# A change to a kernel

A Trainium2 kernel in raw Bass. Each change is traced through the code before it is run; then its result is given, and at the end why.

## The inputs

From the reference program:

~~~python
D_MODEL = 1024
BATCH = 1
SEQ = 256
DEPTH = 2
GRID_W = 64
CTX_LEN = 256
EPS = 1e-6
A_HEADS = 4
A_HEAD_DIM = 128
A_WIDTH = A_HEADS * A_HEAD_DIM
SHORT_CONV_W = 5
DELTA_CHUNK = 64
B_Q_HEADS = 8
B_KV_HEADS = 2
B_HEAD_DIM = 64
B_GROUP = B_Q_HEADS // B_KV_HEADS
B_WIDTH = B_Q_HEADS * B_HEAD_DIM
B_KV_WIDTH = B_KV_HEADS * B_HEAD_DIM
ROPE_AXIS_PAIRS = B_HEAD_DIM // 4
ROPE_THETA = 10000.0
Q_BLOCK = 128
OFF_Z_A = 3 * A_WIDTH
OFF_BA_A = OFF_Z_A + A_WIDTH
OFF_Q_B = OFF_BA_A + 4 * A_HEADS
OFF_K_B = OFF_Q_B + B_WIDTH
OFF_V_B = OFF_K_B + B_KV_WIDTH
HYB_IN_WIDTH = OFF_V_B + B_KV_WIDTH
MIX_WIDTH = A_WIDTH + B_WIDTH
CONF_WIDTH = D_MODEL
CONF_KERNEL = 31
FFN_HIDDEN = ((8 * D_MODEL + 3 * 256 - 1) // (3 * 256)) * 256
N_EVEN = (DEPTH + 1) // 2
N_ODD = DEPTH // 2
F32 = jnp.float32
DEPTH_2 = 4
N_MIXERS = 3
ALPHA = (2.0 * DEPTH_2) ** 0.25
BETA = (8.0 * DEPTH_2) ** -0.25
LN_EPS = 1e-5
HEAD_NORM_EPS = 1e-6
HGRN_EXPAND = 128
HGRN_DK = HGRN_EXPAND
def setup_inputs(seed=0):
    out = dict(first_inputs(seed))
    for name, value in second_inputs(seed + 1).items():
        if name != "x":
            out[name + "_2"] = value
    return out
def setup_inputs(seed=0):
    import zlib
    import numpy as np
    out = dict(_drawn_inputs(seed))
    spreads = {}
    factors = {'g_ffn_post': 2.836,
     'hyb_out_norm': 3.832,
     'hyb_q_norm': 8.0,
     'hyb_k_norm': 8.0,
     'conf_b_in': 8.0,
     'conf_dw_b': 5.493,
     'conf_ln_g': 3.162,
     'conf_ln_b': 8.0,
     'conf_b_out': 5.935,
     'hgrn_norm_w_2': 8.0,
     'hgrn_lb_logits_2': 6.299,
     'mlstm_norm_w_2': 8.0,
     's5_a_re_2': 64.0,
     's5_a_im_2': 63.272,
     's5_log_dt_2': 64.0,
     's5_b_re_2': 64.0,
     's5_b_im_2': 64.0,
     's5_c_re_2': 64.0,
     's5_c_im_2': 64.0}
    for name, (base, spread) in spreads.items():
        noise = np.random.default_rng([zlib.crc32(name.encode()), seed]).standard_normal(out[name].shape)
        drawn = base * np.exp(spread * noise) if base else spread * noise
        out[name] = __import__('jax').numpy.asarray(drawn.astype(out[name].dtype))
    for name, factor in factors.items():
        out[name] = (out[name] * factor).astype(out[name].dtype)
    return out
~~~

## The kernel

This version passes the check below. Parts that the changes do not touch are left out, as marked.

~~~python
from contextlib import ExitStack
import numpy as np
import concourse.bass as bass
from concourse import mybir
F32 = mybir.dt.float32
F32R = mybir.dt.float32r
U32 = mybir.dt.uint32
ALU = mybir.AluOpType
ACT = mybir.ActivationFunctionType
AXX = mybir.AxisListType.X
P = 128
D = 1024
KC = D // P
T = 256
# ... lines 15 to 17 left out
COND = 6 * D // P
SLAB = 2048
SLAB_TILES = SLAB // P
RING = 5
SPLITS = 2
# ... lines 23 to 43 left out
ALPHA = 8.0 ** 0.25
# ... lines 45 to 78 left out
class Signal:
    def __init__(self, sem):
        self.sem, self.count = sem, 0
    def events(self, n):
        first = self.count + 1
        self.count += n
        return [(self.sem, first + i) for i in range(n)]
# ... lines 86 to 90 left out
    def link(self, ins):
        self.count += 1
        ins.then_inc(self.sem, 1)
        self.eng.wait_ge(self.sem, self.count)
# ... lines 95 to 101 left out
        self.ap, self.before, self.full, self.free = ap, before, full, free
class Weights:
    def __init__(self, ring, parts, loaded, used, rounded, split):
        self.ring, self.parts, self.loaded, self.used = ring, parts, loaded, used
        self.rounded, self.split_done = rounded, split
# ... lines 107 to 113 stand in the diff
            self.split_slabs += range(first, first + n)
        self.count += n
        return first
    def next(self, pe):
# ... lines 118 to 120 left out
        if i in self.split_slabs:
            s = self.split_slabs.index(i)
            pe.wait_ge(self.split_done, s + 1)
            return self.parts[:, s % SPLITS, 0, :], self.parts[:, s % SPLITS, 1, :]
        pe.wait_ge(self.loaded[i % RING], 16 * (i // RING + 1))
        return self.ring[:, i % RING, :],
    def free(self, i):
# ... lines 128 to 144 stand in the diff
            s = self.split_to
            i = self.split_slabs[s]
            for half in range(2):
                cols = slice(half * SLAB // 2, (half + 1) * SLAB // 2)
                dve.wait_ge(self.rounded, 2 * s + half + 1)
                ins = dve.tensor_tensor(self.parts[:, s % SPLITS, 1, cols], self.ring[:, i % RING, cols],
                                        self.parts[:, s % SPLITS, 0, cols].bitcast(F32), ALU.subtract)
            ins.then_inc(self.split_done, 1)
            self.split_to += 1
    def matmul(self, pe, *args, **kw):
        mm = pe.matmul(*args, **kw)
        if self.release:
            mm.then_inc(self.used, 1)
            self.release = False
        return mm
    def product(self, pe, out, w, x, start, stop):
# ... lines 161 to 164 left out
class Core:
    def __init__(self, nc, ctx, vec_dram, const_dram):
# ... lines 167 to 175 left out
        self.h = sb("residual", [P, KC, T])
# ... lines 177 to 182 left out
        with nc.sbuf_tensor("work", [P, self.work_n], F32) as work:
            self.work = work
        self.x_parts = sb("input_parts", [P, 2, KC, T], F32R)
# ... lines 186 to 191 left out
        self.loaded = [sem(f"slab_loaded{i}") for i in range(RING)]
        self.used = sem("slab_used")
# ... lines 194 to 200 left out
        self.jobs = 0
        self.counters = {}
        self.sem = sem
        self.weights = Weights(self.ring, weight_parts, self.loaded, self.used, sem("slab_rounded"),
                               sem("slab_split"))
        self.vec_dram, self.const_dram = vec_dram, const_dram
        self.root_free = None
        self.h_ready = None
    def counter(self, name):
        if name not in self.counters:
            self.counters[name] = Signal(self.sem(name))
        return self.counters[name]
    def job(self, free=None):
        b = self.jobs % BANKS
        self.jobs += 1
        job = Job(self.psum[:, b, :], self.last_free[b], self.bank_full[b].event(),
                  free or self.bank_free[b].event())
        self.last_free[b] = job.free
        return job
# ... lines 220 to 222 left out
        job = Job(self.psum[:, b, :], self.last_free[b], None, free)
# ... lines 224 to 227 left out
    def v(self, name, i=0, n=1, rows=P):
        at = VEC_AT[name][0] + i
        return self.vec[0:rows, at:at + n]
# ... lines 231 to 245 left out
def over_chunks(ap, n):
    return ap.unsqueeze(1).broadcast_to([ap.shape[0], n, ap.shape[1]])
# ... lines 248 to 273 left out
        self.k.h_ready = [(self.k.consts_loaded, 64)] * KC
        self.k.parts_ready = None
# ... lines 276 to 302 left out
def add_bias(k, dve, layer, first, n):
    bias = k.v("b_mod", layer * COND + first, n).unsqueeze(2).broadcast_to([P, n, 2])
    return dve.tensor_tensor(k.mods[layer][:, first:first + n, :],
                             mod_columns(k, layer, first, n).rearrange("p (n c) -> p n c", c=2), bias, ALU.add)
def gain(k, dve, layer, i, part, name, cond, add):
# ... lines 308 to 320 left out
        self.jobs = [k.job(e) for e in self.taken]
# ... lines 322 to 335 left out
        for j, job in enumerate(self.jobs):
# ... lines 337 to 345 left out
        for j, job in enumerate(self.jobs):
# ... lines 347 to 359 left out
class BackgroundModulation:
# ... lines 361 to 363 left out
        self.full = core.counter("background_row").events(len(self.work))
# ... lines 365 to 370 left out
        core.background = self
# ... lines 372 to 377 left out
    def fill(self, pe, pieces, last=None):
        k = self.k
        last = len(self.work) if last is None else last
        while pieces and self.at < 2 * last:
            i, half = divmod(self.at, 2)
# ... lines 383 to 396 left out
    def take(self, act, pieces, last=None):
# ... lines 398 to 413 left out
def root_inverse(act, chain, out, sums, eps, free=None):
# ... lines 415 to 420 left out
    return act.activation(out, out, ACT.Exp, scale=-0.5)
# ... lines 422 to 425 left out
def split_normed(k, dve, out, parts, x, gain, shift, hi_ready, ready, out_ready=None):
# ... lines 427 to 437 left out
    def __init__(self, core, x, x_ready, out, gain, shift, split=False, sq_at=AT_SQ):
        self.x, self.x_ready, self.out, self.gain, self.shift = x, x_ready, out, gain, shift
        self.split, self.sq_at = split, sq_at
# ... lines 441 to 443 left out
        self.sq = k.area(self.sq_at, KC, T)
        self.rs = k.area(AT_RS, T)
        self.squared = k.counter("squared").events(KC)
        self.job = k.job()
        self.root = k.counter("root_ready").event()
        self.next_slab = k.weights.count
# ... lines 450 to 490 left out
class OutProjection(Stage):
    def __init__(self, core, x, x_ready, chunks, rms_gain=None, bias=None, ln=None, glu=False, split=False):
        self.x, self.x_ready, self.chunks = x if isinstance(x, tuple) else (x,), x_ready, chunks
        self.split = split
        self.rms_gain, self.bias, self.ln, self.glu = rms_gain, bias, ln, glu
# ... lines 496 to 499 left out
        self.sq = k.area(AT_SQ, KC, T)
        self.rs = k.area(AT_RS, T)
        self.gate = k.area(AT_RS, 2, T)
        self.y_ready = k.counter("y_ready_act" if self.ln is None else "y_ready").events(KC)
# ... lines 504 to 515 left out
        self.root = k.counter("root_ready").event()
        slabs = (2 if self.glu else 1) * self.chunks * KC // SLAB_TILES
        self.slab0 = k.weights.reserve(slabs, len(self.x) == 2)
        self.next_slab = k.weights.count
        self.last_slab = [self.slab0 + (j + 1) * slabs // len(self.out_jobs) - 1 +
                          (1 if (j + 1) * slabs % len(self.out_jobs) else 0) for j in range(len(self.out_jobs))]
        self.h_new = k.counter("residual_ready").events(KC)
# ... lines 523 to 529 left out
        k.h_ready = self.h_new
# ... lines 531 to 549 left out
        for j, job in enumerate(self.out_jobs):
# ... lines 551 to 567 left out
    def scalar(self, act):
# ... lines 569 to 606 left out
        if self.split:
            act.wait_ge(*self.scaled)
            gain, shift = (k.v(n, self.ln * KC, KC) for n in ("ln_g", "ln_b"))
            round_normed(act, self.parts[0], self.y, gain, shift, self.hi_ready)
    def vector(self, dve):
        k = self.k
        if self.ln is None:
# ... lines 614 to 621 left out
            if self.split:
                for c in range(KC):
                    dve.wait_ge(*self.hi_ready[c])
                    dve.tensor_tensor(self.parts[1][:, c, :], k.h[:, c, :], self.parts[0][:, c, :].bitcast(F32),
                                      ALU.subtract).then_inc(self.parts_ready[c][0], 1)
                dve.wait_ge(*self.parts_ready[-1])
            return
        if self.glu:
            for c, job in enumerate(self.out_jobs):
                k.weights.split_through(dve, self.last_slab[c] + 1)
                dve.wait_ge(*self.gated[c])
                dve.tensor_tensor(self.y[:, c, :], job.ap[:, 0:T], self.gate[:, c % 2, :], ALU.mult)\
                   .then_inc(self.gate_used[c][0], 1)
                dve.wait_ge(*self.gate_used[c])
                dve.scalar_tensor_tensor(self.y[:, c, :], k.h[:, c, :], ALPHA, self.y[:, c, :], ALU.mult, ALU.add)\
                   .then_inc(self.y_ready[c][0], 1)
        else:
            for j, job in enumerate(self.out_jobs):
                k.weights.split_through(dve, self.last_slab[j] + 1)
                dve.wait_ge(*job.full)
                for t in range(2):
                    c = 2 * j + t
                    dve.scalar_tensor_tensor(self.y[:, c, :], k.h[:, c, :], ALPHA, job.ap[:, t * T:(t + 1) * T],
                                             ALU.mult, ALU.add).then_inc(self.y_ready[c][0], 1)
        dve.wait_ge(*self.sum_job.full)
        dve.tensor_copy(self.rs, self.sum_job.ap[:, 0:T]).then_inc(self.sum_job.free[0], 1)
        dve.wait_ge(*self.sum_job.free)
        dve.tensor_tensor(self.y, self.y, over_chunks(self.rs, KC), ALU.subtract).then_inc(self.centred[0], 1)
        dve.wait_ge(*self.root)
        gain, shift = (k.v(n, self.ln * KC, KC) for n in ("ln_g", "ln_b"))
        if self.split:
            dve.tensor_tensor(self.y, self.y, over_chunks(self.rs, KC), ALU.mult).then_inc(self.scaled[0], 1)
            dve.wait_ge(*self.scaled)
# ... lines 655 to 657 left out
        for c in range(KC):
            dve.tensor_scalar(k.h[:, c, :], self.y[:, c, :], gain[:, c:c + 1], shift[:, c:c + 1],
                              ALU.mult, ALU.add).then_inc(self.h_new[c][0], 1)
        dve.wait_ge(*self.h_new[-1])
LATE = 4
EXP_LN = "natural_log_exp_and_others"
class NormedProjection(Stage):
    def __init__(self, core, x, x_ready, chunks, ln, glu=False, split=False):
        self.x, self.x_ready, self.chunks = x if isinstance(x, tuple) else (x,), x_ready, chunks
        self.ln, self.glu, self.split = ln, glu, split
        super().__init__(core)
    def setup(self):
        k = self.k
        self.y, self.sq = k.area(AT_Y, KC, T), k.area(AT_SQ, KC, T)
        self.rs, self.mean_sq = k.area(AT_RS, T), k.area(AT_RS + T, T)
        self.gate = k.area(AT_RS, 2, T)
        self.late_sum, self.shift = k.area(AT_HID, T), k.area(AT_HID + T, T)
        self.h_old = k.h_ready
        self.groups = [(c,) for c in range(KC)] if self.glu else [(0, 1), (2, 3), (4, 5), (6,), (7,)]
# ... lines 677 to 684 stand in the diff
            self.gated = k.counter("out_gate").events(KC)
            self.gate_used = k.counter("out_gate_used").events(KC)
        slabs = (2 if self.glu else 1) * self.chunks * KC // SLAB_TILES
        self.slab0 = k.weights.reserve(slabs, len(self.x) == 2)
        self.next_slab = k.weights.count
        per = (2 if self.glu else 1) * self.chunks
        self.last_slab = [self.slab0 + -(-per * (g[-1] + 1) // SLAB_TILES) - 1 for g in self.groups]
        self.out_jobs = []
        for g in self.groups:
            c = g[-1]
# ... lines 695 to 703 stand in the diff
            self.parts_ready = k.counter("normed_ready").events(KC)
            k.parts_ready = self.parts_ready
        k.h_ready = self.h_new
        self.root_free, k.root_free = k.root_free, self.h_new[-1]
    def columns(self, pe, out, n, pause=None):
        k = self.k
        for c in range(self.chunks):
# ... lines 711 to 719 left out
            if n == 0:
                pe.wait_ge(*self.x_ready[c])
# ... lines 722 to 725 left out
    def early_sums(self, pe):
        k = self.k
        begin(pe, self.mean_job)
        pe.wait_ge(*self.sum_ready)
        pe.matmul(self.mean_job.ap[:, 0:T], k.c("mean"), self.late_sum, start=True, stop=False)
        begin(pe, self.var_job)
        pe.wait_ge(*self.sq_ready)
        pe.matmul(self.var_job.ap[:, 0:T], k.c("mean"), self.sq[:, 0, :], start=True, stop=False)
    def tensor(self, pe):
        k = self.k
        for g, job in zip(self.groups, self.out_jobs):
            begin(pe, job)
            for i, c in enumerate(g):
# ... lines 739 to 746 left out
                if c == LATE:
                    begin(pe, self.shift_job)
                    pe.wait_ge(*self.shift_sum)
                    pe.matmul(self.shift_job.ap[:, 0:T], k.c("mean"), self.sq[:, 0, :], start=True, stop=True)                      .then_inc(self.shift_job.full[0], 1)
        pe.wait_ge(*self.y_late[-1])
        pe.matmul(self.mean_job.ap[:, 0:T], k.c("mean"), self.y[:, KC - 1, :], start=False, stop=True)          .then_inc(self.mean_job.full[0], 1)
        pe.wait_ge(*self.squared[-1])
        pe.matmul(self.var_job.ap[:, 0:T], k.c("mean"), self.sq[:, KC - 1, :], start=False, stop=True)          .then_inc(self.var_job.full[0], 1)
    def square(self, act, i, first, n):
        act.wait_ge(*(self.moved if first == 0 else self.y_late[first + n - 1 - LATE]))
# ... lines 757 to 808 stand in the diff
            if g[0] == KC - 2:
                chain.link(dve.tensor_tensor(self.late_sum, y[:, 4, :], y[:, 5, :], add))
                dve.wait_ge(*self.squared[1])
# ... lines 812 to 828 stand in the diff
                    dve.wait_ge(*job.full)
                if c >= LATE:
# ... lines 831 to 837 stand in the diff
                dve.tensor_tensor(sq[:, 0, :], sq[:, 0, :], sq[:, 1, :], add).then_inc(self.shift_sum[0], 1)
            if g[0] == KC - 2:
# ... lines 840 to 882 stand in the diff
        super().__init__(core)
    def setup(self):
        k = self.k
        self.hid = k.area(AT_HID_NEW, 2, T)
        self.parts = k.hid_parts[:, 0], k.hid_parts[:, 1]
        self.slab0 = k.weights.reserve(FC, True)
# ... lines 889 to 892 left out
        self.jobs = [k.job(self.whole[0])]
        self.up_job = k.claim(self.whole[0])
        self.jobs += [k.job(free) for free in self.whole[1:]]
    def tensor(self, pe):
        k = self.k
        for j, job in enumerate(self.jobs):
# ... lines 899 to 904 left out
            if j == 0:
                begin(pe, self.up_job)
                for c in range(KC):
                    pe.wait_ge(*self.x_ready[c])
# ... lines 909 to 916 left out
        for j, job in enumerate(self.jobs):
# ... lines 918 to 922 left out
    def vector(self, dve):
        for j, job in enumerate(self.jobs):
# ... lines 925 to 931 left out
            dve.tensor_tensor(lo, hid, hi.bitcast(F32), ALU.subtract).then_inc(self.ready[j][0], 1)
# ... lines 933 to 937 left out
SPLIT_MIXERS = ("hgrn0", "hgrn1", "mlstm")
# ... lines 939 to 965 left out
class HybridProjection(Stage):
# ... lines 967 to 987 left out
        self.jobs = [k.job(free) for free in self.taken]
# ... lines 989 to 997 left out
        self.squared = k.counter("head_squared").events(len(self.heads))
# ... lines 999 to 1004 left out
        self.rs = [k.area(at, x.shape[1]) for at, (x, _, _) in zip(starts, self.heads)]
        self.batches = [(range(0, 8), k.area(0, starts[8])), (range(8, 13), k.area(starts[8], starts[13] - starts[8]))]
        self.root_exp = k.counter("head_root").events(2)
        self.sq = k.area(starts[-1], 2, T2)
# ... lines 1009 to 1016 left out
        for job, name in zip(self.gate_jobs, ("hyb_beta_w", "hyb_g_w")):
# ... lines 1018 to 1022 left out
        for n, (job, (_, tokens, _)) in enumerate(zip(self.jobs, self.chunks)):
# ... lines 1024 to 1044 left out
    def scalar(self, act):
# ... lines 1046 to 1058 left out
        k.act.link(act.activation(self.g_abs, self.g_abs, ACT.Exp, scale=-1.0))
        act.activation(self.g_abs, self.g_abs, ACT.Ln, bias=k.eps[0:8, 2:3]).then_inc(self.gate_exp[0], 1)
# ... lines 1061 to 1065 left out
        for n, (job, (x, tokens, kind)) in enumerate(zip(self.jobs, self.chunks)):
# ... lines 1067 to 1079 left out
        for i, (x, _, scale) in enumerate(self.heads):
# ... lines 1081 to 1089 left out
            act.activation(self.rs[i], self.sum_jobs[i].ap[:, 0:n], ACT.Ln, bias=k.eps[:, 0:1],
                           scale=scale).then_inc(self.log_ready[i][0], 1)
# ... lines 1092 to 1095 left out
    def vector(self, dve):
        k = self.k
        chain = k.dve
# ... lines 1099 to 1124 left out
        for i, (x, _, _) in enumerate(self.heads):
            n = x.shape[1]
            dve.wait_ge(*self.root_exp[0 if i < 8 else 1])
            gain = (P ** -0.5 if i < 4 else 1.0) if i < 8 else k.v("hyb_q_norm" if i < 12 else "hyb_k_norm")
# ... lines 1129 to 1141 left out
class HybridAttention(Stage):
# ... lines 1143 to 1167 left out
    def tensor(self, pe):
# ... lines 1169 to 1175 left out
        for u in range(len(self.units) + 1):
            if u < len(self.units):
                j, half, t = self.units[u]
# ... lines 1179 to 1201 left out
    def scalar(self, act):
# ... lines 1203 to 1206 left out
        for u in range(len(self.units) + 1):
            if u < len(self.units):
# ... lines 1209 to 1211 left out
                act.activation(self.probs[:, u % 2, :], self.score_jobs[u].ap[:, :], ACT.Exp,
                               bias=k.cols[:, 1, u:u + 1], scale=0.125, accum_out=k.cols[:, 2, u:u + 1])\
# ... lines 1214 to 1225 left out
    def vector(self, dve):
        k = self.k
        for u in range(len(self.units) + 1):
# ... lines 1229 to 1237 left out
            if u >= 2 and u % 2 == 0:
                m = u // 2 - 1
                j, half, _ = self.units[u - 1]
# ... lines 1241 to 1248 left out
        self.job = k.job(self.turned)
# ... lines 1250 to 1286 left out
class Delta(Stage):
# ... lines 1288 to 1312 left out
        self.x_ready = k.counter("inverse_x").events(4 * len(LEVELS))
# ... lines 1314 to 1354 left out
        for i, (job, src) in enumerate(zip(self.tok_jobs, (self.kf, self.kf, self.vf, self.vf))):
# ... lines 1356 to 1457 left out
        for i, job in enumerate(self.tok_jobs):
# ... lines 1459 to 1493 left out
    def vector(self, dve):
        k, s, chain = self.k, self.seq, self.k.dve
# ... lines 1496 to 1551 left out
        for g, (d, t) in enumerate(self.groups):
            last = (P - 1) * (1 - d)
# ... lines 1554 to 1615 left out
        self.squared = k.counter("readout_squared").events(TT)
        self.o = k.area(H_K, TT, A_HEADS, P)
        self.sq = k.area(H_V, TT, A_HEADS, P)
        self.jobs = k.take(TT)
        self.root = k.counter("readout_root").events(TT)
# ... lines 1621 to 1676 left out
DVE_TAPS = CONV_C - PE_TAPS
class ConformerIn(Stage):
    def __init__(self, core, x, x_ready):
        self.x, self.x_ready = x, x_ready
# ... lines 1681 to 1685 left out
        self.gate = k.area(F_G, 2, T)
# ... lines 1687 to 1691 left out
        self.gated = k.counter("conf_gate").events(KC)
        self.ready = k.counter("conf_u").events(KC)
        self.conv_ready = k.counter("convolved").events(KC)
        self.jobs, self.tap_jobs = [], []
# ... lines 1696 to 1725 left out
    def make_taps(self, act, c):
# ... lines 1727 to 1729 left out
        for i in range(PE_TAPS):
            ins = act.activation(self.taps[:, c % 2, i, :], k.c("ident"), ACT.Identity,
                                 scale=k.v("conf_dw_w", (DVE_TAPS + i) * KC + c))
        ins.then_inc(self.taps_ready[c][0], 1)
    def scalar(self, act):
        k = self.k
        self.make_taps(act, 0)
        for j, job in enumerate(self.jobs):
# ... lines 1738 to 1740 left out
            act.activation(self.gate[:, j % 2, :], job.ap[:, T:2 * T], ACT.Sigmoid,
                           bias=k.v("conf_b_in", KC + j)).then_inc(self.gated[j][0], 1)
# ... lines 1743 to 1774 left out
class ConformerNorm(Stage):
    def __init__(self, core, x, x_ready):
        self.x, self.x_ready = x, x_ready
# ... lines 1778 to 1780 left out
        self.sq, self.rs = k.area(AT_SQ, KC, T), k.area(AT_RS, T)
        self.mean_job = k.job()
        self.var_job = k.job()
        self.centred = k.counter("centred").event()
        self.squared = k.counter("squared").events(KC)
        self.root = k.counter("root_ready").event()
        self.scaled = k.counter("norm_scaled").event()
# ... lines 1788 to 1790 left out
        for job, src, ready in ((self.mean_job, self.x, self.x_ready), (self.var_job, self.sq, self.squared)):
# ... lines 1792 to 1796 left out
    def scalar(self, act):
# ... lines 1798 to 1805 left out
        for c in range(KC):
            act.activation(self.x[:, c, :], self.x[:, c, :], ACT.Silu, bias=k.v("conf_ln_b", c),
                           scale=k.v("conf_ln_g", c)).then_inc(self.ready[c][0], 1)
# ... lines 1809 to 1817 left out
def conformer(k):
# ... lines 1819 to 1822 left out
    return [pre, conv, norm, OutProjection(k, conv.conv, norm.ready, KC, rms_gain=k.coef[:, 2, :],
                                           bias=k.v("conf_b_out", 0, KC))]
# ... lines 1825 to 1833 left out
def project_columns(k, pe, x, x_ready, jobs):
    for j, job in enumerate(jobs):
        begin(pe, job)
        slab = [s.rearrange("p (k c) -> p k c", k=KC) for s in k.weights.next(pe)]
        for half in range(2):
            for c in range(KC):
                if j == 0:
                    pe.wait_ge(*x_ready[c])
                mm = k.weights.product(pe, job.ap[:, half * T:(half + 1) * T],
                                       [s[:, c, half * P:(half + 1) * P] for s in slab],
                                       [part[:, c, :] for part in x], c == 0, c == KC - 1)
        mm.then_inc(job.full[0], 1)
def project_tokens(k, pe, x, jobs):
    for job in jobs:
# ... lines 1848 to 1857 left out
class HgrnIn(Stage):
# ... lines 1859 to 1863 left out
        self.x_ready = k.parts_ready
        self.slab0 = k.weights.reserve(16, True)
# ... lines 1866 to 1872 left out
        self.jobs = [k.job(e) for e in self.q_ready + self.f_taken + self.v_ready + self.g_ready]
# ... lines 1874 to 1885 left out
    def tensor(self, pe):
        k = self.k
        x = k.x_parts[:, 0], k.x_parts[:, 1]
        project_columns(k, pe, x, self.x_ready, self.jobs[0:8])
        project_tokens(k, pe, x, self.jobs[8:12])
        project_columns(k, pe, x, self.x_ready, self.jobs[12:16])
    def scalar(self, act):
# ... lines 1893 to 1898 stand in the diff
            act.wait_ge(*self.bound_sums)
            act.activation(self.small[:, 56:72], self.small[:, 56:72], ACT.Ln).then_inc(self.bound_log[0], 1)
        for j in range(4):
            round_to(j + 1)
# ... lines 1903 to 1910 left out
        k.act.link(act.activation(self.kk, self.raw, ACT.Sigmoid, scale=-1.0))
        round_to(9)
        k.act.link(act.activation(self.soft, self.raw, ACT.Abs))
        k.act.link(act.activation(self.soft, self.soft, ACT.Exp, scale=-1.0))
        round_to(10)
        act.activation(self.soft, self.soft, ACT.Ln, bias=k.eps[:, 2:3]).then_inc(self.log1p[0], 1)
        round_to(11)
        if self.layer:
# ... lines 1919 to 1922 left out
            act.activation(self.soft, self.soft, ACT.Ln, bias=k.eps[:, 2:3]).then_inc(self.log_sum[0], 1)
# ... lines 1924 to 1928 left out
        for j in range(4):
            round_to(12 + j + 1)
            act.wait_ge(*self.jobs[12 + j].full)
            act.activation(self.g[:, 2 * j:2 * j + 2, :], pair(self.jobs[12 + j]), ACT.Silu)\
# ... lines 1933 to 1938 stand in the diff
            most, rest = s[:, 72:80], s[:, 80:88]
            chain.link(dve.tensor_tensor(rest, logits[1], logits[2], ALU.max))
            chain.link(dve.tensor_tensor(rest, rest, logits[3], ALU.max))
# ... lines 1942 to 1959 left out
            dve.tensor_tensor(s[:, 112:120], rest, most, ALU.subtract).then_inc(self.bound[0], 1)
            dve.wait_ge(*self.bound)
        def split_to(n):
# ... lines 1963 to 1992 left out
class HgrnAttention(Stage):
# ... lines 1994 to 2016 left out
    def tensor(self, pe):
        k = self.k
        q, kk = self.src.q, self.src.kk
        for l, b in enumerate(H_LEVELS):
# ... lines 2021 to 2030 left out
            for j, job in enumerate(self.jobs[l]):
# ... lines 2032 to 2034 left out
                for i in range(4):
                    h = 4 * (j // 2) + i
                    left, right = (e, e) if b else (kk, q)
# ... lines 2038 to 2079 left out
    def vector(self, dve):
# ... lines 2081 to 2085 left out
        def halves(ap, b):
# ... lines 2087 to 2112 left out
        rs = self.e[:, 0, :].rearrange("p (c t) -> p c t", t=T)
        gain = k.v("hgrn_norm_w", 1 if self.src.layer else 0)
        for j in range(4):
            dve.wait_ge(*self.root[j])
# ... lines 2117 to 2121 left out
    def take(self, dve, l):
# ... lines 2123 to 2126 left out
        for j, job in enumerate(self.jobs[l]):
            dve.wait_ge(*job.full)
            data = job.ap[:, :].rearrange("p (h c) -> p h c", c=P)
# ... lines 2130 to 2153 left out
L_DEN = L_DT + 2 * 3 * P
L_EN = L_DEN + 2 * T
L_SQ = M_K
L_ROWS = M_B
class MlstmIn(Stage):
    def setup(self):
        k = self.k
        self.x_ready = k.parts_ready
        self.slab0 = k.weights.reserve(12, True)
        self.qk, self.v, self.o = k.area(M_Q, KC, T), k.area(M_V, TT, D), k.area(M_G, KC, T)
        self.pad = k.area(L_PAD, KC, T + CONV_M - 1)
        self.rows = k.area(L_ROWS, 8, T)
        self.gate_taken = k.counter("mlstm_gate_taken").events(2)
        self.gate_jobs = [k.job(e) for e in self.gate_taken]
        self.qk_taken = k.counter("mixer_q").events(4)
# ... lines 2169 to 2174 left out
        self.log1p = k.counter("log1p_ready").event()
        self.rows_ready = k.counter("mlstm_rows").event()
        self.a_taken = k.counter("mlstm_a_columns").event()
        self.a_job = k.job(self.a_taken)
    def tensor(self, pe):
        k = self.k
        for job, name in zip(self.gate_jobs, ("mlstm_i_w", "mlstm_f_w")):
            begin(pe, job)
            w = k.v(name, 0, KC * 8).rearrange("p (k c) -> p k c", k=KC)
            for c in range(KC):
                pe.wait_ge(*self.x_ready[c])
                mm = pe.matmul(job.ap[0:8, 0:T], w[:, c, :], k.h[:, c, :], start=(c == 0), stop=(c == KC - 1))
            mm.then_inc(job.full[0], 1)
        x = k.x_parts[:, 0], k.x_parts[:, 1]
        project_columns(k, pe, x, self.x_ready, self.jobs[0:4])
        project_tokens(k, pe, x, self.jobs[4:8])
        project_columns(k, pe, x, self.x_ready, self.jobs[8:12])
        begin(pe, self.a_job)
        pe.wait_ge(*self.rows_ready)
        for t in range(TT):
            mm = pe.transpose(self.a_job.ap[:, t * 8:t * 8 + 8], self.rows[0:8, 1, t * P:(t + 1) * P],
                              k.c("ident", 0, 8, rows=8))
        mm.then_inc(self.a_job.full[0], 1)
    def scalar(self, act):
# ... lines 2199 to 2210 left out
        act.activation(r[0:8, 3, :], r[0:8, 3, :], ACT.Ln, bias=k.eps[0:8, 2:3]).then_inc(self.log1p[0], 1)
# ... lines 2212 to 2224 left out
        for j in range(4):
            k.weights.round_through(act, self.slab0 + 8 + j + 1)
            act.wait_ge(*self.jobs[8 + j].full)
            act.activation(self.o[:, 2 * j:2 * j + 2, :], pair(self.jobs[8 + j]), ACT.Sigmoid)\
               .then_inc(self.o_ready[j][0], 1)
    def vector(self, dve):
        k, chain, r = self.k, self.k.dve, self.rows
        for e in self.x_ready:
            dve.wait_ge(*e)
        dve.memset(self.pad[:, :, 0:3], 0.0).then_inc(self.edge[0], 1)
        dve.wait_ge(*self.log1p)
        chain.link(dve.tensor_scalar(r[0:8, 2, :], r[0:8, 2, :], 0.0, None, ALU.min))
        chain.link(dve.tensor_tensor(r[0:8, 2, :], r[0:8, 2, :], r[0:8, 3, :], ALU.subtract))
        chain.link(dve.tensor_tensor_scan(r[0:8, 4, :], k.eps[0:8, 2:3].broadcast_to([8, T]), r[0:8, 2, :], 0.0, ALU.mult, ALU.add))
        chain.link(dve.tensor_tensor(r[0:8, 1, :], r[0:8, 0, :], r[0:8, 4, :], ALU.subtract))
        chain.link(dve.tensor_tensor_scan(r[0:8, 5, :], r[0:8, 1, :], r[0:8, 1, :], 0.0, ALU.max, ALU.max))
        dve.scalar_tensor_tensor(r[0:8, 6, :], r[0:8, 4, :], -1.0, r[0:8, 5, :], ALU.mult, ALU.subtract)\
# ... lines 2242 to 2259 left out
class MlstmAttention(Stage):
# ... lines 2261 to 2288 left out
    def tensor(self, pe):
# ... lines 2290 to 2293 left out
        for h in range(HEADS + 1):
# ... lines 2295 to 2307 left out
            if h >= 1:
# ... lines 2309 to 2312 left out
                for i in range(2):
                    for t in range(2):
                        left = k.c("ones") if i else src.v[:, t, w * P:(w + 1) * P]
# ... lines 2316 to 2655 left out
def parts(k, which):
    out = [Start(k)]
    a = k.area(AT_A, KC, T)
    for name, follower in zip(which, list(which[1:]) + [None]):
# ... lines 2660 to 2666 left out
        elif name.startswith("ffn_rms"):
            pre = PreNorm(k, k.h[:, :, :], k.h_ready, k.area(AT_Y, KC, T), k.coef[:, 3, :], k.mod[:, 3 * KC:4 * KC, 0],
                          split=True)
# ... lines 2670 to 2856 left out
~~~

## The check

Each version is built for the chip and then run in the instruction-level simulator with its race detector on. The run must end, and the outputs must be finite and agree with the reference within bounds. A version can fail by a data race, a semaphore race, a deadlock, NaN or inf, wrong values, a read of memory that it has not written, or a refusal by the build. The simulator fills memory that was never written with NaN and refuses most reads of bytes that still belong to an earlier tile. The race detector takes semaphore waits and drains, with what follows from them, as order. Queue order serves between TensorE's matmuls and transposes, except in the row-tile case below; on another engine it does not order a compute instruction's write after an earlier compute instruction's read, whatever the distance. It also counts as data races, when nothing orders them, two engines on one PSUM bank and 32-partition quadrant, reads included; two matmuls from different row tiles of one tiling mode into one bank and quadrant; and two Pool instructions in which different Q7 cores both read or both write the same 16 partitions, the cores being counted from each operand's start partition. A wait on an engine's compute instruction covers its earlier compute instructions. Most reads of SBUF or PSUM bytes last written under another tensor's name are refused, padding included.

## Change 1, to the kernel above

~~~diff
--- before.py
+++ after.py
@@ -107,7 +107,7 @@
         self.at, self.release = 0, False
         self.split_slabs = []
         self.count = 0
-        self.rounded_to = self.split_to = 0
+        self.rounded_to = self.split_to = self.half_at = 0
     def reserve(self, n, split):
         first = self.count
         if split:
@@ -128,17 +128,21 @@
         if i in self.split_slabs:
             return self.split_done, self.split_slabs.index(i) + 1
         return self.used, i + 1
-    def round_through(self, act, last):
+    def round_through(self, act, last, halves=2, left=None):
         while self.rounded_to < len(self.split_slabs) and self.split_slabs[self.rounded_to] <= last:
             s = self.rounded_to
             i = self.split_slabs[s]
-            act.wait_ge(self.loaded[i % RING], 16 * (i // RING + 1))
-            if s >= SPLITS:
-                act.wait_ge(self.used, self.split_slabs[s - SPLITS] + 1)
-            for half in range(2):
+            if self.half_at == 0:
+                act.wait_ge(self.loaded[i % RING], 16 * (i // RING + 1))
+                if s >= SPLITS:
+                    act.wait_ge(*(left or (self.used, self.split_slabs[s - SPLITS] + 1)))
+            for half in range(self.half_at, halves):
                 cols = slice(half * SLAB // 2, (half + 1) * SLAB // 2)
                 act.activation(self.parts[:, s % SPLITS, 0, cols], self.ring[:, i % RING, cols], ACT.Identity)\
                    .then_inc(self.rounded, 1)
+            self.half_at = halves % 2
+            if halves == 1:
+                return
             self.rounded_to += 1
     def split_through(self, dve, last):
         while self.split_to < len(self.split_slabs) and self.split_slabs[self.split_to] <= last:
@@ -677,8 +681,8 @@
         self.y_ready = k.counter("y_ready").events(LATE)
         self.y_late = k.counter("y_late").events(KC - LATE)
         self.squared = k.counter("y_squared").events(4)
-        (self.shift_sum, self.moved, self.sum_ready, self.sq_ready, self.mean_copied,
-         self.var_taken) = k.counter("norm_sums").events(6)
+        (self.shift_sum, self.moved, self.sum_ready, self.sq_ready,
+         self.var_taken) = k.counter("norm_sums").events(5)
         self.shifted, self.mean_squared = k.counter("norm_sums_act").events(2)
         self.root = k.counter("root_ready").event()
         if self.glu:
@@ -695,9 +699,9 @@
             self.out_jobs.append(k.job(self.gate_used[c] if self.glu else (self.y_ready + self.y_late)[c]))
             if LATE in g:
                 self.shift_job = k.job(self.shifted)
-        self.mean_job, self.var_job = k.job(self.mean_copied), k.job(self.var_taken)
         self.scaled = k.counter("y_scaled").events(KC)
-        self.h_new = k.counter("residual_ready").events(2) + k.counter("residual_ready_act").events(KC - 2)
+        self.mean_job, self.var_job = k.job(self.scaled[-1]), k.job(self.var_taken)
+        self.h_new = k.counter("residual_ready_act").events(KC)
         if self.split:
             self.hi_ready = k.counter("input_rounded").events(KC)
             self.parts = k.x_parts[:, 0], k.x_parts[:, 1]
@@ -757,52 +761,73 @@
         act.activation(self.sq[:, first:first + n, :], self.y[:, first:first + n, :], ACT.Square)           .then_inc(self.squared[i][0], 1)
     def scalar(self, act):
         k = self.k
+        early = len(self.x) == 1 and self.split
         for g, job, last in zip(self.groups, self.out_jobs, self.last_slab):
             if g[0] == KC - 1:
                 self.square(act, 2, 6, 1)
             k.weights.round_through(act, last + 1)
+            if g[0] == KC - 1:
+                if early:
+                    k.weights.round_through(act, self.next_slab + 1)
+                if not self.glu:
+                    act.preload_act_table_set(EXP_LN)
             if self.glu:
                 act.wait_ge(*job.full)
                 if g[0] >= 2:
                     act.wait_ge(*self.gate_used[g[0] - 2])
-                act.activation(self.gate[:, g[0] % 2, :], job.ap[:, T:2 * T], ACT.Sigmoid)                   .then_inc(self.gated[g[0]][0], 1)
+                act.activation(self.gate[:, g[0] % 2, :], job.ap[:, T:2 * T], ACT.Sigmoid)\
+                   .then_inc(self.gated[g[0]][0], 1)
             if g[0] == LATE:
                 act.wait_ge(*self.shift_job.full)
-                act.activation(self.shift, self.shift_job.ap[:, 0:T], ACT.Copy, scale=-2.0)                   .then_inc(self.shifted[0], 1)
+                act.activation(self.shift, self.shift_job.ap[:, 0:T], ACT.Copy, scale=-2.0)\
+                   .then_inc(self.shifted[0], 1)
             if g[0] == KC - 2:
                 self.square(act, 0, 0, 4)
                 self.square(act, 1, 4, 2)
-        act.preload_act_table_set(EXP_LN)
-        if len(self.x) == 1 and self.split:
-            k.weights.round_through(act, self.next_slab + 1)
         self.square(act, 3, 7, 1)
-        act.wait_ge(*self.mean_copied)
-        act.activation(self.mean_sq, self.late_sum, ACT.Square).then_inc(self.mean_squared[0], 1)
+        if self.glu:
+            act.preload_act_table_set(EXP_LN)
+        act.wait_ge(*self.mean_job.full)
+        act.activation(self.mean_sq, self.mean_job.ap[:, 0:T], ACT.Square).then_inc(self.mean_squared[0], 1)
+        if not early and self.split:
+            k.weights.round_through(act, self.next_slab + 1, halves=1, left=self.out_jobs[-1].full)
         act.wait_ge(*self.var_taken)
         k.act.link(act.activation(self.rs, self.rs, ACT.Ln, bias=k.eps[:, 1:2]))
         act.activation(self.rs, self.rs, ACT.Exp, scale=-0.5).then_inc(self.root[0], 1)
-        gain, shift = (k.v(n, self.ln * KC, KC) for n in ("ln_g", "ln_b"))
+        shift = k.v("ln_b", self.ln * KC, KC)
+        def residual(c):
+            act.wait_ge(*self.scaled[c])
+            act.activation(k.h[:, c, :], self.y[:, c, :], ACT.Identity, bias=shift[:, c:c + 1])\
+               .then_inc(self.h_new[c][0], 1)
+        if not self.split:
+            for c in range(KC):
+                residual(c)
+            k.weights.round_through(act, self.next_slab)
+            return
         for c in range(KC):
             act.wait_ge(*self.scaled[c])
-            if self.split:
-                act.activation(self.parts[0][:, c, :], self.y[:, c, :], ACT.Identity, scale=gain[:, c:c + 1],
-                               bias=shift[:, c:c + 1]).then_inc(self.hi_ready[c][0], 1)
-            if c >= 2:
-                act.activation(k.h[:, c, :], self.y[:, c, :], ACT.Identity, scale=gain[:, c:c + 1],
-                               bias=shift[:, c:c + 1]).then_inc(self.h_new[c][0], 1)
-        if not self.split:
-            k.weights.round_through(act, self.next_slab)
+            act.activation(self.parts[0][:, c, :], self.y[:, c, :], ACT.Identity, bias=shift[:, c:c + 1])\
+               .then_inc(self.hi_ready[c][0], 1)
+        if not early:
+            k.weights.round_through(act, self.next_slab + 1)
+        for c in range(KC):
+            residual(c)
     def vector(self, dve):
         k, chain = self.k, self.k.dve
         add, mult, subtract = ALU.add, ALU.mult, ALU.subtract
         y, sq = self.y, self.sq
+        early = len(self.x) == 1 and self.split
         for e in self.h_old:
             dve.wait_ge(*e)
         for g, job, last in zip(self.groups, self.out_jobs, self.last_slab):
+            if g[0] == KC - 1:
+                dve.wait_ge(*self.squared[2])
+                dve.tensor_tensor(sq[:, 0, :], sq[:, 0, :], sq[:, 6, :], add).then_inc(self.sq_ready[0], 1)
             k.weights.split_through(dve, last + 1)
             if g[0] == LATE:
                 dve.wait_ge(*self.shifted)
-                dve.tensor_tensor(y[:, 0:4, :], y[:, 0:4, :], over_chunks(self.shift, 4), add)                   .then_inc(self.moved[0], 1)
+                dve.tensor_tensor(y[:, 0:4, :], y[:, 0:4, :], over_chunks(self.shift, 4), add)\
+                   .then_inc(self.moved[0], 1)
                 for c in range(LATE, KC):
                     ins = dve.scalar_tensor_tensor(y[:, c, :], k.h[:, c, :], ALPHA, self.shift, mult, add)
                 chain.link(ins)
@@ -812,17 +837,15 @@
                 chain.link(dve.tensor_tensor(sq[:, 0:2, :], sq[:, 0:2, :], sq[:, 2:4, :], add))
                 chain.link(dve.tensor_tensor(sq[:, 0:2, :], sq[:, 0:2, :], sq[:, 4:6, :], add))
                 chain.link(dve.tensor_tensor(sq[:, 0, :], sq[:, 0, :], sq[:, 1, :], add))
-            if g[0] == KC - 1:
-                dve.wait_ge(*self.squared[2])
-                dve.tensor_tensor(sq[:, 0, :], sq[:, 0, :], sq[:, 6, :], add).then_inc(self.sq_ready[0], 1)
-                if len(self.x) == 1 and self.split:
-                    k.weights.split_through(dve, self.next_slab + 1)
+            if g[0] == KC - 1 and early:
+                k.weights.split_through(dve, self.next_slab + 1)
             for i, c in enumerate(g):
                 data = job.ap[:, i * T:(i + 1) * T]
                 if self.glu:
                     dve.wait_ge(*self.gated[c])
                     product = sq[:, c, :] if c >= LATE else y[:, c, :]
-                    dve.tensor_tensor(product, job.ap[:, 0:T], self.gate[:, c % 2, :], mult)                       .then_inc(self.gate_used[c][0], 1)
+                    dve.tensor_tensor(product, job.ap[:, 0:T], self.gate[:, c % 2, :], mult)\
+                       .then_inc(self.gate_used[c][0], 1)
                     dve.wait_ge(*self.gate_used[c])
                     data = product
                 else:
@@ -831,7 +854,8 @@
                     dve.tensor_tensor(y[:, c, :], y[:, c, :], data, add).then_inc(self.y_late[c - LATE][0], 1)
                     dve.wait_ge(*self.y_late[c - LATE])
                 else:
-                    dve.scalar_tensor_tensor(y[:, c, :], k.h[:, c, :], ALPHA, data, mult, add)                       .then_inc(self.y_ready[c][0], 1)
+                    dve.scalar_tensor_tensor(y[:, c, :], k.h[:, c, :], ALPHA, data, mult, add)\
+                       .then_inc(self.y_ready[c][0], 1)
             if g[-1] == LATE - 1:
                 dve.wait_ge(*self.y_ready[-1])
                 chain.link(dve.tensor_tensor(sq[:, 0:2, :], y[:, 0:2, :], y[:, 2:4, :], add))
@@ -840,43 +864,43 @@
                 dve.tensor_tensor(self.late_sum, self.late_sum, y[:, 6, :], add).then_inc(self.sum_ready[0], 1)
         if self.root_free:
             dve.wait_ge(*self.root_free)
-        dve.wait_ge(*self.mean_job.full)
-        dve.tensor_copy(self.late_sum, self.mean_job.ap[:, 0:T]).then_inc(self.mean_copied[0], 1)
-        dve.wait_ge(*self.mean_copied)
-        def centre(first):
-            return dve.tensor_tensor(y[:, first:first + 2, :], y[:, first:first + 2, :],
-                                     over_chunks(self.late_sum, 2), subtract)
-        centre(0)
-        chain.link(centre(2))
         dve.wait_ge(*self.var_job.full)
         dve.wait_ge(*self.mean_squared)
         dve.tensor_tensor(self.rs, self.var_job.ap[:, 0:T], self.mean_sq, subtract).then_inc(self.var_taken[0], 1)
-        dve.wait_ge(*self.root)
         gain, shift = (k.v(n, self.ln * KC, KC) for n in ("ln_g", "ln_b"))
-        def lower(c):
+        def centre(first):
+            return dve.tensor_tensor(y[:, first:first + 2, :], y[:, first:first + 2, :],
+                                     over_chunks(self.mean_job.ap[:, 0:T], 2), subtract)
+        def scale(first):
+            for c in (first, first + 1):
+                dve.scalar_tensor_tensor(y[:, c, :], y[:, c, :], gain[:, c:c + 1], self.rs, mult, mult)\
+                   .then_inc(self.scaled[c][0], 1)
+        def lower(first):
             if not self.split:
                 return
-            dve.wait_ge(*self.hi_ready[c])
-            dve.wait_ge(*self.h_new[c])
-            dve.tensor_tensor(self.parts[1][:, c, :], k.h[:, c, :], self.parts[0][:, c, :].bitcast(F32), subtract)               .then_inc(self.parts_ready[c][0], 1)
-        for c in range(2):
-            dve.tensor_tensor(y[:, c, :], y[:, c, :], self.rs, mult).then_inc(self.scaled[c][0], 1)
-        for c in range(2):
-            dve.wait_ge(*self.scaled[c])
-            dve.tensor_scalar(k.h[:, c, :], y[:, c, :], gain[:, c:c + 1], shift[:, c:c + 1], mult, add)               .then_inc(self.h_new[c][0], 1)
-        for c in range(2, KC, 2):
-            if c >= LATE:
-                chain.link(centre(c))
-            dve.tensor_tensor(y[:, c, :], y[:, c, :], self.rs, mult).then_inc(self.scaled[c][0], 1)
-            dve.tensor_tensor(y[:, c + 1, :], y[:, c + 1, :], self.rs, mult).then_inc(self.scaled[c + 1][0], 1)
-            lower(c - 2)
-            lower(c - 1)
-        lower(KC - 2)
-        lower(KC - 1)
-        for e in self.h_new:
-            dve.wait_ge(*e)
+            for c in (first, first + 1):
+                dve.wait_ge(*self.hi_ready[c])
+                dve.scalar_tensor_tensor(self.parts[1][:, c, :], y[:, c, :], shift[:, c:c + 1],
+                                         self.parts[0][:, c, :].bitcast(F32), add, subtract)\
+                   .then_inc(self.parts_ready[c][0], 1)
+        centre(0)
+        chain.link(centre(2))
+        dve.wait_ge(*self.root)
+        scale(0)
+        scale(2)
+        lower(0)
+        chain.link(centre(4))
+        scale(4)
+        lower(2)
+        chain.link(centre(6))
+        scale(6)
+        lower(4)
+        lower(6)
         if self.split:
             dve.wait_ge(*self.parts_ready[-1])
+            k.weights.split_through(dve, self.next_slab + 1)
+        for e in self.scaled:
+            dve.wait_ge(*e)
 class GateUp(Stage):
     def __init__(self, core, x, x_ready):
         self.x, self.x_ready = x, x_ready
@@ -1893,6 +1917,7 @@
         k = self.k
         def round_to(n):
             k.weights.round_through(act, self.slab0 + n)
+        round_to(1)
         if self.layer:
             act.wait_ge(*self.bound_shift)
             act.activation(self.small[:, 0:56], self.small[:, 0:56], ACT.Exp).then_inc(self.bound_exp[0], 1)
@@ -1933,6 +1958,7 @@
                .then_inc(self.g_ready[j][0], 1)
     def vector(self, dve):
         k, chain = self.k, self.k.dve
+        k.weights.split_through(dve, self.slab0 + 1)
         s = self.small
         logits = [k.v("lb_logits", i * KC, KC) for i in range(4)]
         if self.layer:
~~~

### Trace

1. The diff, hunk by hunk.
   - `Weights`: adds `half_at`. `round_through` gains `halves` and `left`, and touches `parts`, `rounded`, `loaded` and `used`.
   - `setup`: drops `mean_copied`. The mean bank's free event becomes `scaled[-1]`, and `h_new` is eight events of `residual_ready_act`.
   - `scalar`: moves the table preload and the rounding. `mean_sq` reads the PSUM bank `mean_job`. All eight chunks of `k.h` are written by ScalarE, last.
   - `vector`, first part: `sq_ready` moves ahead of `split_through`.
   - `vector`, tail: `centre` reads PSUM, `scale` folds in the gain, and `lower` reads `y` and `shift` instead of `k.h`. The waits on `h_new` go; waits on `scaled` and a `split_through` come.
   - `HgrnIn`: one early round and one early split.

2. Half rounding. Take next_slab = i with split index s.
   - The call with `halves=1` waits on `loaded` and on `left`, then runs `range(0, 1)`. `rounded` becomes 2s+1, `half_at` becomes 1, and it returns with `rounded_to` still s.
   - The later call skips the waits and runs `range(1, 2)`. `rounded` becomes 2s+2, `half_at` becomes 0 and `rounded_to` becomes s+1.
   - VectorE's `wait_ge(self.rounded, 2 * s + half + 1)` sees both values.
   - Does `left` release the right slot? `out_jobs[-1].full` follows every slab of this stage, slab i-2 included. The count closes.

3. PSUM bank of the mean. ScalarE waits on `mean_job.full`, reads the bank and increments `mean_squared`. VectorE waits on `var_job.full` and `mean_squared` before its first `centre`, so the two engines' reads of that bank are ordered. The bank is handed on at `scaled[-1]`, which comes after `chain.link(centre(6))`. Each `centre` has one SBUF and one PSUM tensor input, within the Trainium skill's PSUM rule of at most one PSUM tensor input to VectorE. Closed.

4. `y` and `rs`.
   - `chain.link(centre(2))` also covers `centre(0)`. `scale` follows `root`, so `rs` is complete.
   - `scaled` rises 1 to 8 in chunk order. ScalarE reads `y[c]` only after `scaled[c]`.
   - `lower` reads `y[c]` after `hi_ready[c]`, which ScalarE raised after its wait on `scaled[c]`; the read after write closes transitively.
   - Earlier readers of y[7] are TensorE's mean matmul and ScalarE's square; both precede `var_job.full`.
   - `mean_sq` shares the gate's second half. In the GLU case the wait on `y_late[3]` in `square(act, 3, 7, 1)` follows the last gate read.

5. `sq_ready` moved up. It waits on `squared[2]`, which ScalarE raises before its `round_through` in the same group. The addition's input `sq[:, 0]` was linked in group KC-2. No cycle appears.

6. Who relied on the removed `dve.wait_ge(*self.h_new[c])` in `lower`? Formerly `parts_ready[c]` implied that `k.h[:, c, :]` had been written, because `lower` waited for it and read it. Now `parts_ready[c]` implies only `y[c]` scaled and both input parts written.
   - `HgrnIn.tensor` reads `k.x_parts`, so it is served.
   - `MlstmIn` sets `self.x_ready = k.parts_ready`. Its gate loop does `pe.wait_ge(*self.x_ready[c])` and then `pe.matmul(job.ap[0:8, 0:T], w[:, c, :], k.h[:, c, :], ...)`. That operand is `k.h`, not the parts.
   - No printed wait on `h_ready` stands before that matmul, and the diff leaves it unchanged.

7. When is `k.h` written? "mlstm" is in `SPLIT_MIXERS`, so its predecessor has `split` set. With a two-part input (the feed-forward's `hid_parts`), `early` is false. ScalarE then runs the eight `hi_ready` writes, then `round_through(act, self.next_slab + 1)`, and only then `residual(0)` to `residual(7)`.
   - Chunk 0: VectorE's `lower(0)` follows `hi_ready[0]` and `hi_ready[1]` and raises `parts_ready[0]`. TensorE may issue the first gate matmul then, with `k.h[:, 0]` still holding the previous residual.
   - Chunk 7: `parts_ready[7]` follows `hi_ready[7]`, also ahead of `residual(0)`.

8. Is this unordered, or ordered the wrong way? The round covers slab i and slab i+1. For slab i+1 the wait is `(self.used, self.split_slabs[s - SPLITS] + 1)`, which is `used >= i`, since this stage's slabs are split and lie directly before.
   - `free` returns `self.used, i + 1` for a slab i that is not split, and `matmul` increments once whenever `release` is set. This count fits a release by the first matmul of the following slab; the lines of `next` that set `release` are left out.
   - On that reading `used >= i` needs the first matmul on slab i, which is in `MlstmIn`'s `project_columns`, after both gate loops. The Trainium skill states that matmuls start and complete in program order.
   - Every gate read of `k.h` is then finished before ScalarE passes its wait and writes `k.h`. The detector sees an ordered read before write, and the gates are computed from the old residual on every schedule.
   - If `release` works otherwise, the same pair is an unordered read and write, a data race.

9. Does that wait also make a cycle? ScalarE completes both halves of slab i before waiting for slab i+1. VectorE can split slab i, so `split_done` lets TensorE start it. Besides free banks, the gate loops need only `parts_ready`, which is complete by then. TensorE increments `used`, ScalarE proceeds, and VectorE's split of slab i+1 follows. No deadlock.

10. Other effect of the dropped waits: VectorE leaves the stage after `scaled`, while ScalarE may still read `y` in `residual`. `MlstmIn.vector` then does `dve.memset(self.pad[:, :, 0:3], 0.0)`. Whether `L_PAD` overlaps `AT_Y` depends on offsets left out, so this race stays possible but unproven. The `HgrnIn` calls come at stage start and find those slabs already rounded or split when a split `NormedProjection` precedes.

11. Weighing. The mean bank, the half rounding and the `y` chain close. The gate matmuls of `MlstmIn` lose the only order that put the new `k.h` before them. By the printed counts they read the finite, initialised previous residual, ordered before its replacement. The input and forget gates should therefore come out finite but wrong. A data race is the second possibility, through step 8's left-out line or step 10's overlap. The forecast is wrong values.

Verdict before the run: it gives wrong values (chance of passing: 8 in 100).

### Result

The version failed with a data race.

~~~text
RaceCondition: Single-core race (core 0)
WRITE(residual) without proper synchronization with prior op READ(residual) which is PE instruction #7911, but this WRITE is only synchronized with PE instructions through #7910.
Prior Instruction I-9985 :  PE Matmult wait:S[normed_ready]>=57 out=[dt.float32@psum_set+3072:[[4096, 8], [1, 256]]] in=[dt.float32@residual_set:[[2048, 128], [1, 256]], dt.float32@vectors_set+741:[[1101, 128], [1, 8]]] start_tensor_calc=True stop_tensor_calc=False tile_size=(128, 32) tile_position=(0, 0) 
Current Instruction I-19566 : ACT Activation wait:S[y_scaled]>=9 out=[dt.float32@residual_set:[[2048, 128], [1, 256]]] in=[dt.float32@work_set+4096:[[25600, 128], [1, 256]], dt.float32@vectors_set+1045:[[1101, 128], [1, 1]], 1, 0] func=ActivationFunctionType.Identity  update:S[residual_ready_act]++1
~~~

## Trying a fix

Steps 6 and 7 found it: PE #7911, waiting on `normed_ready>=57`, is chunk 0's gate matmul; the ACT write waiting on `y_scaled>=9` is `residual(0)`. Step 8's order fails: `last + 1` already rounds slab i, so `left` replaces the `used` wait for i+1. Stage exit likewise drops `h_new`.

~~~diff
--- before.py
+++ after.py
@@ -900,5 +900,5 @@
             dve.wait_ge(*self.parts_ready[-1])
             k.weights.split_through(dve, self.next_slab + 1)
-        for e in self.scaled:
+        for e in self.h_new:
             dve.wait_ge(*e)
 class GateUp(Stage):
@@ -2186,4 +2186,5 @@
         k = self.k
         self.x_ready = k.parts_ready
+        self.h_ready = k.h_ready
         self.slab0 = k.weights.reserve(12, True)
         self.qk, self.v, self.o = k.area(M_Q, KC, T), k.area(M_V, TT, D), k.area(M_G, KC, T)
@@ -2209,5 +2210,5 @@
             w = k.v(name, 0, KC * 8).rearrange("p (k c) -> p k c", k=KC)
             for c in range(KC):
-                pe.wait_ge(*self.x_ready[c])
+                pe.wait_ge(*self.h_ready[c])
                 mm = pe.matmul(job.ap[0:8, 0:T], w[:, c, :], k.h[:, c, :], start=(c == 0), stop=(c == KC - 1))
             mm.then_inc(job.full[0], 1)
~~~

Each gate matmul now follows the ScalarE write of its chunk, and VectorE leaves the stage after ScalarE's last read of `y`. No cycle appears: after the first half of slab i+1 the second half waits on nothing, so `residual` needs no TensorE progress. No event count changes, and `project_columns` still waits for the parts. A hidden second race in left-out stage lines is the main risk. Chance of passing: 86 in 100.

The patched version passed the check.

The run confirms that the gate loop's wait on `self.h_ready[c]` with the `h_new` exit clears the race; nothing was run on a chip. The gate wait is the cure. The exit wait restores order that no run shows to be needed, and gives up VectorE's early leave while ScalarE runs `residual`. The `left` explanation holds only with `early` false, which rests on left-out lines. With `early` true change 1 has the same race, and the gate wait of the patch orders the pair on either branch.

## Why change 1 failed

The rule comes from the code and the message: a wait on `parts_ready[c]` orders only what precedes its increment. Before the change, `lower` held `dve.wait_ge(*self.h_new[c])`, so that increment also implied a written `k.h[:, c, :]`.

A chip is harmed too: engines synchronise only through semaphores, so gates can take the old residual. Not run.

The trace in hindsight. Steps 6 and 7 found the right pair. Step 7 then took "`early` is false" from a guessed feed-forward predecessor. Step 8 built "an ordered read before write" on that branch, on a guessed reading of `release`, and on a `used` wait that is not issued there. The half that step 2 follows is slab i+1's, not slab i's, and slab i-1 held its slot before.

The printed `early = len(self.x) == 1 and self.split` allows the other branch. There `round_through(act, self.next_slab + 1)` runs in group KC-1, and the later call is skipped by `if not early`. ScalarE then goes from the `hi_ready` loop straight to `residual(c)`, and nothing printed makes it wait for the gate matmuls. Either branch, followed through, shows the race. "On every schedule" was therefore unfounded, and step 9 examined only one branch, with the same wait that is not issued. Step 11 carried "ordered before its replacement" into the forecast, so it put wrong values ahead of the data race that the detector reports.

Step 7 also has `parts_ready[0]` follow `hi_ready[1]`. The loop in `lower` waits per chunk, so `hi_ready[0]` suffices.

Step 10's suspected `pad` overlap was never shown. In the patched version the `memset` comes after VectorE's wait on `h_new`, so after ScalarE's reads of `y` in `residual`, whether or not the areas overlap.

To carry over. When a change removes a wait ahead of a semaphore's increment, list every consumer of that semaphore and check each buffer it reads or writes. Before claiming that another wait supplies the order, follow every branch of the flag that decides where that wait is issued, and work out which slabs the earlier calls have already handled.
